# A change to a kernel

A Trainium2 kernel in Tile. Each change is traced through the code before it is run; then its result is given, and at the end why.

## The reference

~~~python
import jax, jax.numpy as jnp
from jax import lax
import numpy as np
D_MODEL = 1024
BATCH = 1
SEQ = 2048
DEPTH = 1
HGRN_KDIM = 128
HGRN_VDIM = 128
HGRN_HEADS = D_MODEL // HGRN_KDIM
HGRN_WIDTH = HGRN_HEADS * HGRN_KDIM
GLA_CHUNK = 64
SG_CHUNK = 128
SG_GROUP_CH = 128
SG_GROUPS = D_MODEL // SG_GROUP_CH
SG_WIDTH = SG_GROUPS * SG_GROUP_CH
IN_SPLITS = (HGRN_WIDTH, HGRN_WIDTH, HGRN_WIDTH, HGRN_WIDTH, HGRN_WIDTH,
             SG_WIDTH, SG_WIDTH, SG_WIDTH, D_MODEL, D_MODEL)
IN_WIDTH = 5 * HGRN_WIDTH + 3 * SG_WIDTH + 2 * D_MODEL
RMS_EPS = 1e-6
LN_EPS = 1e-5
LB_FLOOR = 1e-20
kernel_name = "hgrn2_spatial_gating_hybrid_encoder"
def _rmsnorm(x, w, eps=RMS_EPS):
    xf = x.astype(jnp.float32)
    y = xf * lax.rsqrt(jnp.mean(xf * xf, axis=-1, keepdims=True) + eps)
    return (y * w.astype(jnp.float32)).astype(x.dtype)
def _layernorm(x, w, b, eps=LN_EPS):
    xf = x.astype(jnp.float32)
    mu = jnp.mean(xf, axis=-1, keepdims=True)
    var = jnp.mean(jnp.square(xf - mu), axis=-1, keepdims=True)
    y = (xf - mu) * lax.rsqrt(var + eps)
    return (y * w.astype(jnp.float32) + b.astype(jnp.float32)).astype(x.dtype)
def _gla_chunked(q, k, v, log_f):
    b, h, s, dk = q.shape
    dv = v.shape[-1]
    n = s // GLA_CHUNK
    def to_chunks(t):
        return jnp.moveaxis(t.reshape(b, h, n, GLA_CHUNK, t.shape[-1]), 2, 0)
    qc, kc, vc = to_chunks(q), to_chunks(k), to_chunks(v)
    gc = jnp.cumsum(to_chunks(log_f), axis=-2)
    mask = jnp.tril(jnp.ones((GLA_CHUNK, GLA_CHUNK), dtype=bool))[:, :, None]
    def step(state, xs):
        qb, kb, vb, gb = xs
        diff = gb[..., :, None, :] - gb[..., None, :, :]
        decay = jnp.where(mask, jnp.exp(jnp.where(mask, diff, 0.0)), 0.0)
        attn = jnp.einsum('bhtd,bhsd,bhtsd->bhts', qb, kb, decay)
        o = jnp.einsum('bhts,bhsv->bhtv', attn, vb)
        o = o + jnp.einsum('bhtd,bhdv->bhtv', qb * jnp.exp(gb), state)
        g_last = gb[..., -1:, :]
        k_dec = kb * jnp.exp(g_last - gb)
        state = state * jnp.exp(g_last[..., 0, :])[..., None] + jnp.einsum('bhsd,bhsv->bhdv', k_dec, vb)
        return state, o
    state0 = jnp.zeros((b, h, dk, dv), jnp.float32)
    _, outs = lax.scan(step, state0, (qc, kc, vc, gc))
    return jnp.moveaxis(outs, 0, 2).reshape(b, h, s, dv)
def _hgrn2_forget(f_raw, lb):
    z = f_raw.astype(jnp.float32)
    k = (1.0 - lb) * jax.nn.sigmoid(-z)
    log_f = jnp.logaddexp(jnp.log(jnp.maximum(lb, LB_FLOOR)),
                          jnp.log1p(-lb) + jax.nn.log_sigmoid(z))
    return k, log_f
def _hgrn2_branch(q_raw, ffwd_raw, fbwd_raw, i_raw, g_raw, lb_fwd, lb_bwd, gnorm_w):
    b, s, _ = q_raw.shape
    def heads(t):
        return t.reshape(b, s, HGRN_HEADS, -1).transpose(0, 2, 1, 3).astype(jnp.float32)
    def flip(t):
        return jnp.flip(t, axis=2)
    q = heads(jax.nn.silu(q_raw)) * (HGRN_KDIM ** -0.5)
    v = heads(i_raw)
    k_f, g_f = _hgrn2_forget(ffwd_raw, lb_fwd)
    k_b, g_b = _hgrn2_forget(fbwd_raw, lb_bwd)
    o_fwd = _gla_chunked(q, heads(k_f), v, heads(g_f))
    o_bwd = flip(_gla_chunked(flip(q), flip(heads(k_b)), flip(v), flip(heads(g_b))))
    o = (o_fwd + o_bwd).transpose(0, 2, 1, 3)
    o = _rmsnorm(o, gnorm_w).reshape(b, s, HGRN_HEADS * HGRN_VDIM)
    return (o * jax.nn.silu(g_raw.astype(jnp.float32))).astype(q_raw.dtype)
def _spatial_gating_branch(u_raw, v_raw, g_raw, ln_w, ln_b, w_s, b_s):
    b, s, _ = u_raw.shape
    u = jax.nn.gelu(u_raw)
    v = _layernorm(jax.nn.gelu(v_raw), ln_w, ln_b)
    vc = v.reshape(b, s // SG_CHUNK, SG_CHUNK, SG_GROUPS, SG_GROUP_CH)
    mixed = jnp.einsum('gts,bnsgc->bntgc', w_s, vc) + b_s.T[None, None, :, :, None]
    return u * mixed.reshape(b, s, SG_WIDTH) * jax.nn.silu(g_raw)
def setup_inputs(seed: int = 0) -> dict:
    key = jax.random.key(seed)
    ks = jax.random.split(key, 16)
    f32 = jnp.float32
    x = jax.random.normal(ks[0], (BATCH, SEQ, D_MODEL), f32)
    norm_w = 1.0 + 0.05 * jax.random.normal(ks[1], (DEPTH, D_MODEL), f32)
    w_in = jax.random.normal(ks[2], (DEPTH, D_MODEL, IN_WIDTH), f32) * D_MODEL ** -0.5
    lower_bounds = 0.1 * jax.random.normal(ks[3], (DEPTH, 2, HGRN_WIDTH), f32)
    gnorm_w = 1.0 + 0.05 * jax.random.normal(ks[4], (DEPTH, HGRN_VDIM), f32)
    ln_w = 1.0 + 0.05 * jax.random.normal(ks[5], (DEPTH, SG_WIDTH), f32)
    ln_b = 0.02 * jax.random.normal(ks[6], (DEPTH, SG_WIDTH), f32)
    w_s = jax.random.normal(ks[7], (DEPTH, SG_GROUPS, SG_CHUNK, SG_CHUNK), f32) * SG_CHUNK ** -0.5
    b_s = 1.0 + 0.1 * jax.random.normal(ks[8], (DEPTH, SG_GROUPS, SG_CHUNK), f32)
    w_proj_a = jax.random.normal(ks[9], (DEPTH, HGRN_WIDTH, D_MODEL), f32) * HGRN_WIDTH ** -0.5
    w_proj_b = jax.random.normal(ks[10], (DEPTH, SG_WIDTH, D_MODEL), f32) * SG_WIDTH ** -0.5
    w_out = jax.random.normal(ks[11], (DEPTH, D_MODEL, D_MODEL), f32) * D_MODEL ** -0.5
    final_norm_w = 1.0 + 0.05 * jax.random.normal(ks[12], (D_MODEL,), f32)
    return {"x": x, "norm_w": norm_w, "w_in": w_in, "lower_bounds": lower_bounds,
            "gnorm_w": gnorm_w, "ln_w": ln_w, "ln_b": ln_b, "w_s": w_s, "b_s": b_s,
            "w_proj_a": w_proj_a, "w_proj_b": w_proj_b, "w_out": w_out,
            "final_norm_w": final_norm_w}
def reference(x, norm_w, w_in, lower_bounds, gnorm_w, ln_w, ln_b, w_s, b_s,
              w_proj_a, w_proj_b, w_out, final_norm_w):
    lb = jax.nn.softmax(lower_bounds.astype(jnp.float32), axis=0)
    lb = jnp.cumsum(lb, axis=0) - lb[0]
    split_points = []
    acc = 0
    for size in IN_SPLITS[:-1]:
        acc += size
        split_points.append(acc)
    for layer in range(DEPTH):
        h = _rmsnorm(x, norm_w[layer])
        proj = jnp.einsum('bsd,de->bse', h, w_in[layer])
        (q_raw, ffwd_raw, fbwd_raw, i_raw, ga_raw,
         u_raw, v_raw, gb_raw, ma_raw, mb_raw) = jnp.split(proj, split_points, axis=-1)
        y_a = _hgrn2_branch(q_raw, ffwd_raw, fbwd_raw, i_raw, ga_raw,
                            lb[layer, 0], lb[layer, 1], gnorm_w[layer])
        y_b = _spatial_gating_branch(u_raw, v_raw, gb_raw, ln_w[layer], ln_b[layer],
                                     w_s[layer], b_s[layer])
        merged = (jax.nn.sigmoid(ma_raw) * jnp.einsum('bsw,wd->bsd', y_a, w_proj_a[layer])
                  + jax.nn.sigmoid(mb_raw) * jnp.einsum('bsw,wd->bsd', y_b, w_proj_b[layer]))
        x = x + jnp.einsum('bsd,de->bse', merged, w_out[layer])
    return _rmsnorm(x, final_norm_w)
_drawn_inputs = setup_inputs
def setup_inputs(seed=0):
    import zlib
    import numpy as np
    out = dict(_drawn_inputs(seed))
    spreads = {}
    factors = {'gnorm_w': 3.749, 'ln_w': 5.637, 'ln_b': 26.586, 'b_s': 3.136}
    for name, (base, spread) in spreads.items():
        noise = np.random.default_rng([zlib.crc32(name.encode()), seed]).standard_normal(out[name].shape)
        drawn = base * np.exp(spread * noise) if base else spread * noise
        out[name] = __import__('jax').numpy.asarray(drawn.astype(out[name].dtype))
    for name, factor in factors.items():
        out[name] = (out[name] * factor).astype(out[name].dtype)
    return out
~~~

## The kernel

This version passes the check below. Parts that the changes do not touch are left out, as marked.

~~~python
from collections import deque
from contextlib import ExitStack
from functools import partial
import concourse.bass as bass
import concourse.tile as tile
from concourse import mybir
from concourse._compat import with_exitstack
from concourse.masks import make_identity, make_lower_triangular, make_upper_triangular
F32 = mybir.dt.float32
F16 = mybir.dt.float16
BF16 = mybir.dt.bfloat16
I32 = mybir.dt.int32
AF = mybir.ActivationFunctionType
ALU = mybir.AluOpType
AX = mybir.AxisListType
PSUM = bass.MemoryType.PSUM
DRAM = bass.MemoryType.DRAM
P = 128
T = 2048
D = 1024
KT = D // P
H = 8
NT = T // P
NSEG = 4
SEG = 512
U = 256
# ... lines 27 to 29 left out
C_Q, C_FF, C_FB, C_I, C_GA, C_U, C_V, C_GB, C_MA, C_MB = (1024 * i for i in range(10))
UP, DOWN = 2.0 ** 60, 2.0 ** -60
F_MIN = 1e-35
Q_MAX = 100.0
# ... lines 34 to 39 stand in the diff
        self.gen, self.rate, self.credit, self.done = gen, rate, 0.0, False
    def step(self):
        self.credit += self.rate
        while self.credit >= 1 and not self.done:
            self.credit -= 1
            self.advance()
    def advance(self):
        self.done = next(self.gen, self) is self
        return not self.done
    def drain(self):
        while not self.done:
            self.advance()
class Make:
    def __init__(self, tr, src, raw, n=None, scale=None, z=None):
        self.tr, self.nc, self.src, self.pool, self.n, self.z = tr, tr.nc, src, raw, n, z
        self.s, self.inv = scale or (None, None)
        self.lasting = False
        self.blocks, self.slots = {}, {}
    def load(self):
        self.raw = self.pool.tile([P, 2, 1024], F32, name="raw")
        self.src(self.raw)
    def square(self):
        ss = self.tr.sm.tile([P, 2], F32, name="wss2")
        junk = self.block(B11).rearrange("p i n -> p (i n)")
        for h in range(2):
            self.nc.scalar.activation(out=junk, in_=self.raw[:, h], func=AF.Square, accum_out=ss[:, h:h + 1])
        self.sb = self.tr.sm.tile([P, 2], BF16, name="wsb2")
        self.nc.scalar.activation(out=self.sb, in_=ss, func=AF.Copy)
    def scale(self):
        set_scale(self.tr, [self])
    def block(self, part):
        if part not in self.blocks:
# ... lines 72 to 77 stand in the diff
        return self.block(part)[:, i]
    def split(self, part, src):
        hi, lo = (self.out(i, part) for i in range(2))
        if len(src.shape) == 3:
            hi, lo = (o.rearrange("p (k n) -> p k n", n=src.shape[2]) for o in (hi, lo))
        self.nc.scalar.activation(out=hi, in_=src, func=AF.Copy, scale=self.s)
        self.nc.vector.scalar_tensor_tensor(out=lo, in0=src, scalar=self.s, in1=hi, op0=ALU.mult, op1=ALU.subtract)
    def sub(self, out, x, y, op=ALU.subtract):
        self.nc.vector.tensor_tensor(out=out, in0=x, in1=y, op=op)
    def steps(self):
        if self.z is not None:
            v = self.raw.rearrange("p h (i t) -> p h i t", i=2)
            a11, a21, a12, a22 = (v[:, h, i] for h in range(2) for i in range(2))
            def second():
                self.split(A22, a22)
                self.sub(a22, a21, a22, ALU.add)
                self.sub(a21, a11, a21)
            def fourth():
                self.sub(a11, a22, a11)
                self.split(S2, a11)
                self.split(A12, a12)
                self.sub(a12, a12, a11)
            return [lambda: self.split(A11, a11), second, lambda: self.split(S1, a22), fourth,
                    lambda: self.split(S4, a12), lambda: self.split(S3, a21)]
        v = self.raw.rearrange("p h (k c n) -> p h k c n", c=2, n=self.n)
        b11, b12, b21, b22 = (v[:, h, :, c] for h in range(2) for c in range(2))
        def first():
            self.split(B11, b11)
            self.sub(b11, b12, b11)
            self.sub(b12, b22, b12)
        def third():
            self.split(B22, b22)
            self.sub(b22, b22, b11)
        def fourth():
            self.split(T2, b22)
            self.split(B21, b21)
# ... lines 114 to 119 stand in the diff
    for m in makes:
        m.s, m.inv = s, inv
class Trunk:
    def __init__(self, ctx, tc, x, nw, w_in, lower_bounds, gnorm_w, ln_w, ln_b, wsT, bs,
# ... lines 124 to 126 left out
        self.nw, self.lower_bounds, self.gnorm_w = nw, lower_bounds, gnorm_w
        self.ln_w, self.ln_b, self.wsT_d, self.bs_d = ln_w, ln_b, wsT, bs
        self.w_proj_a, self.w_proj_b, self.w_out, self.fnw = w_proj_a, w_proj_b, w_out, fnw
        self.now, self.jobs, self.streams, self.tail, self.written = 0, {}, [], None, set()
# ... lines 131 to 136 stand in the diff
        if dt <= 0:
            f()
        else:
            self.jobs.setdefault(self.now + dt, []).append(f)
    def tick(self):
        self.now += 1
        for f in self.jobs.pop(self.now, ()):
            f()
        self.streams = [s for s in self.streams if not s.done]
        for s in self.streams:
            s.step()
    def product(self, g, part):
        next(g)
        self.passed += part
# ... lines 151 to 158 stand in the diff
        self.tail = g, part
    def flush_tail(self):
        if self.tail is not None:
            tail, self.tail = self.tail, None
            self.product(*tail)
    def add_blocks(self, pool, names):
        for n in names:
            self.free.append((pool, n))
    def take_block(self):
        pool, n = next(s for s in self.free if s[0] is not self.leaving)
# ... lines 169 to 172 left out
    def consts(self):
        nc, tc, ctx = self.nc, self.tc, self.ctx
        c = self.c = ctx.enter_context(tc.tile_pool(name="consts", bufs=1))
        self.sm = ctx.enter_context(tc.tile_pool(name="small", bufs=2))
# ... lines 177 to 179 left out
        self.ones = c.tile([P, P], F32, name="ones")
        nc.vector.memset(self.ones, 1.0)
# ... lines 182 to 185 left out
        self.isx = c.tile([P, 1], F32, name="isx")
        self.sx = c.tile([P, 1], F32, name="sx")
        self.fmin = c.tile([P, 4, 8], F32, name="fmin")
        nc.gpsimd.memset(self.fmin, 1.0)
        self.qss = c.tile([P, H * NSEG], F32, name="qss")
        self.yss = [[c.tile([P, 16], F32, name=f"yss_{i}_{p}") for p in range(2)] for i in range(3)]
# ... lines 192 to 202 stand in the diff
    def decays(self):
        nc, tc, c = self.nc, self.tc, self.c
        with tc.tile_pool(name="ctmp", bufs=1) as ct:
# ... lines 206 to 212 stand in the diff
            nc.vector.tensor_tensor(out=e, in0=e, in1=r, op=ALU.mult)
            nc.vector.tensor_tensor(out=e, in0=e, in1=e, op=ALU.subtract)
            self.fa = c.tile([P, 2, H], F32, name="fa")
            nc.vector.tensor_scalar(out=self.fa, in0=e, scalar1=LB_FLOOR, scalar2=None, op0=ALU.max)
            self.fb = c.tile([P, 2, H], F32, name="fb")
            nc.vector.tensor_scalar(out=self.fb, in0=e, scalar1=-1.0, scalar2=1.0, op0=ALU.mult, op1=ALU.add)
            self.fbu = c.tile([P, 2, H], F32, name="fbu")
            nc.vector.tensor_scalar(out=self.fbu, in0=self.fb, scalar1=UP, scalar2=None, op0=ALU.mult)
    def pow2(self, s, inv, ss, room=0):
# ... lines 222 to 226 left out
        nc.vector.tensor_scalar(out=inv, in0=t, scalar1=2.0 ** (64 - 15 + room), scalar2=None,
                                op0=ALU.mult)
        nc.vector.reciprocal(out=s, in_=inv)
    def scale(self, sums, names, bufs):
        nc, sm = self.nc, self.sm
        self.scaled = self.now
        pb = self.px.tile([P, SEG], F32, name="px")[:, 0:1]
        for i, sb in enumerate(sums):
            self.pin(nc.tensor.matmul(pb, self.ones16, sb, start=(i == 0), stop=(i == len(sums) - 1)))
        s = sm.tile([P, 1], F32, name=names[0], bufs=4)
        inv = sm.tile([P, 1], F32, name=names[1], bufs=bufs)
        self.pow2(s, inv, pb, room=1)
        return s, inv
    def rstd(self, ss, n):
        nc = self.nc
        r = self.sm.tile([P, 1], F32, name="rstd")
        self.pin(nc.gpsimd.tensor_scalar(out=ss, in0=ss, scalar1=1.0 / n, scalar2=RMS_EPS, op0=ALU.mult, op1=ALU.add))
        self.pin(nc.gpsimd.tensor_tensor(out=r, in0=ss, in1=self.mhalf, op=ALU.pow))
# ... lines 245 to 250 stand in the diff
        return xt
    def bank_a(self, n=None):
# ... lines 253 to 264 stand in the diff
            nc.scalar.activation(out=xz[:, :, :, SEG * S4 + c0:SEG * S4 + c0 + P],
                                 in_=xts[i].rearrange("p (a b t) -> p a b t", a=4, b=2), func=AF.Square, accum_out=ss)
            norm[i] = self.rstd(ss, D)
        def turn(i, h, bank):
# ... lines 269 to 275 stand in the diff
        def high(a, pt):
            nc.scalar.activation(out=part(0, a), in_=pt, func=AF.Copy, scale=self.sx)
        def low(a, pt):
            nc.vector.scalar_tensor_tensor(out=part(1, a), in0=pt, scalar=self.sx, in1=part(0, a),
                                           op0=ALU.mult, op1=ALU.subtract)
        def add(out, pt, y, op):
            nc.vector.scalar_tensor_tensor(out=out, in0=pt, scalar=self.sx, in1=y, op0=ALU.mult, op1=op)
        def put(a, src, by=1.0):
            hi, lo = (part(n, a) for n in range(2))
            nc.scalar.activation(out=hi, in_=src, func=AF.Copy, scale=by)
            if by == 1.0:
                nc.vector.tensor_tensor(out=lo, in0=src, in1=hi, op=ALU.subtract)
# ... lines 288 to 313 stand in the diff
        yield
        add(s2, p12, s2, ALU.add)
        put(S4, s2)
        put(S3, f21)
        yield
    def seven(self, mm, su, take, pre=None, width=SEG):
        def bank(kind):
            tags = self.rot[kind]
            tags.rotate()
            pool, tag = tags[0]
            return pool.tile([P, SEG], F32, name="bank", tag=tag, bufs=1)[:, 0:width]
        pre = pre or (lambda i, j: None)
        def copy(ps):
            t = self.zs.tile([P, SEG], F32, name="zs")[:, 0:width]
            self.nc.scalar.activation(out=t, in_=ps, func=AF.Copy, scale=su)
            return t
        pre(0, 1)
        a = bank("a")
        mm(a, 0, True)
        b = bank("b")
        first = (self.rot["b"][0], width) not in self.written
        self.written.update((self.rot["b"][0], w) for w in {U, width})
        if first:
            p1 = copy(a)
            yield
            mm(b, 3, True)
            take(0, 0, b, p1)
        else:
            self.nc.scalar.activation(out=b, in_=a, func=AF.Copy)
# ... lines 343 to 365 left out
        yield
    def mm12(self, ps, lhs, rhs, start):
        nc = self.nc
        for k in range(4):
            for n, (x, y) in enumerate(((0, 0), (0, 1), (1, 0))):
                nc.tensor.matmul(ps, lhs(x, k), rhs(y, k), start=start and not (k or n),
                                 stop=k == 3 and n == 2, skip_group_check=True)
    def release(self, makes, part):
        for m in makes:
            del m.blocks[part]
            self.free.append(m.slots.pop(part))
    def ch_group(self, p, m, su, take, last, pre=None):
        xz = self.XZ[p]
        def mm(ps, n, start):
            x, y = PRODUCTS[n]
            b = m.blocks[y]
            self.mm12(ps, lambda i, k: b[:, i, P * k:P * (k + 1)], lambda i, k: xz[:, k, i, SEG * x:SEG * (x + 1)],
# ... lines 383 to 385 left out
        return self.seven(mm, su, take, pre)
    def tok_group(self, p, t0, ts, ms, su, take, last):
        xz = self.XZ[p]
        def mm(ps, n, start):
            x, y = PRODUCTS[n]
            for sl in range(ts):
                c = SEG * x + P * (t0 + sl)
                self.mm12(ps[:, U * sl:U * (sl + 1)], lambda i, k: xz[:, k, i, c:c + P],
                          lambda i, k: ms[k // 2].blocks[y][:, i, U * (k % 2):U * (k % 2 + 1)], start and not sl)
# ... lines 395 to 400 stand in the diff
        return more
    def func(self, ps, su, more, func):
        v = self.value(ps, su, more)
# ... lines 404 to 406 left out
    def silu7(self, ps, su, more, by=1.0):
# ... lines 408 to 425 left out
    def unscale(self, inv, winv):
        su = self.sm.tile([P, 1], F32, name="su", bufs=8)
        self.nc.gpsimd.tensor_tensor(out=su, in0=inv, in1=winv, op=ALU.mult)
        return su
# ... lines 430 to 450 left out
    def z_scale(self, kind, p):
        nc, sm = self.nc, self.sm
        s1 = sm.tile([P, 1], F32, name="zss")
# ... lines 454 to 457 left out
    def plan_make(self, m):
        self.at(2, m.scale)
        def steps(a, b):
            for f in m.steps()[a:b]:
                f()
        for n in range(4):
            self.at(3 + n, partial(steps, *((0, 1), (1, 2), (2, 4), (4, 6))[n]))
    def plan_pair(self, ms, t0, load=True):
        for j, m in enumerate(ms):
            if load:
                self.at(t0 - 3, m.load)
            self.at(t0 + 1 + j, m.square)
        self.at(t0 + 4, lambda: set_scale(self, ms))
        def steps(n):
            for m in ms:
                m.steps()[n]()
        for n in range(6):
            self.at(t0 + 5 + n, partial(steps, n))
    def keep(self, kind, p, u, i, j, y, junk):
        nc = self.nc
        at = 4 * u + 2 * j + i
        nc.scalar.activation(out=junk, in_=y, func=AF.Square, accum_out=self.yss[kind][p][:, at:at + 1])
        nc.scalar.dma_start(out=self.y_d[kind][p][u][:, j, i], in_=y)
    def i_take(self, w, p, t0, ts, su):
        nc = self.nc
        def take(i, j, ps, more):
            t = self.value(ps, su, more)
            if t is None:
                t = self.zs.tile([P, SEG], F32, name="zs")[:, 0:U * ts]
                nc.scalar.activation(out=t, in_=ps, func=AF.Copy, scale=su)
            s, hp = 2 * p + i, 2 * w + j
            for hh in range(2):
                nc.sync.dma_start(out=self.vh_d[s][hp][:, hh, t0:t0 + ts, :],
                                  in_=t.rearrange("p (n h c) -> p h n c", n=ts, h=2)[:, hh])
            self.have.update(("v", hp, s, n) for n in range(t0, t0 + ts))
        return take
    def v_take(self, w, p, qa, su):
        nc, sm = self.nc, self.sm
        V = {}
        def take(i, j, ps, more):
            b = 2 * p + i
            if i not in V:
                V[i] = self.vp.tile([P, 2, SEG], F32, name="V", bufs=2), set()
            vt, got = V[i]
            got.add(j)
            v = self.value(ps, su, more)
            half = lambda z: z.rearrange("p (n c) -> p n c", n=2)
            nc.scalar.activation(out=vt[:, :, U * j:U * (j + 1)], in_=half(ps if v is None else v),
# ... lines 506 to 518 left out
            nc.gpsimd.tensor_scalar(out=r, in0=mv[:, :, 1], scalar1=LN_EPS, scalar2=1.0, op0=ALU.add, op1=ALU.mult)
# ... lines 520 to 522 left out
            def norm(t, n):
                nc.vector.tensor_scalar(out=t[:, n], in0=t[:, n], scalar1=mv[:, n, 0:1], scalar2=r[:, n:n + 1],
                                        op0=ALU.subtract, op1=ALU.mult)
            def mix(t, h, uu):
                u = 2 * h + uu
                ps = self.bank_a().rearrange("p (j n) t -> p j n t", j=2)
                for j in range(2):
                    for n in range(2):
# ... lines 531 to 548 stand in the diff
        R = dict(side="right", reuse_waits="tile")
        with ExitStack() as es:
            E = es.enter_context
            bka = E(tc.tile_pool(name="bk_a", bufs=1, **R))
            self.add_blocks(bka, [f"a{n}" for n in range(17)])
            self.add_blocks(self.bk, [f"b{n}" for n in range(10)])
# ... lines 555 to 586 stand in the diff
                            if n in (2, 3) and t < 3:
# ... lines 588 to 612 stand in the diff
            self.vp = E(tc.tile_pool(name="vp", bufs=1, **R))
            self.bst = self.vp.tile([P, NT, 2, 6], F32, name="bst")
            nc.sync.dma_start(out=self.lnw, in_=self.ln_w)
            nc.sync.dma_start(out=self.lnb, in_=self.ln_b)
            nc.sync.dma_start(out=self.gw, in_=self.gnorm_w)
            for w in range(2):
                su = self.unscale(V[w][0].inv, self.isx)
                if w == 0:
                    self.plan_pair(V[1], 12)
                for n in range(4):
                    p, qa = n // 2, n % 2
                    if w and n == 2:
                        self.leaving = bka
                        self.at(2, self.units[0].load)
                        self.at(5, self.units[0].square)
                    if w and n == 3:
                        self.plan_make(self.units[0])
                    if not w and n in (1, 2):
                        self.at(2, partial(self.mixing_bias, n - 1))
                    self.play(self.tok_group(p, 2 * qa, 2, V[w], su, self.v_take(w, p, qa, su), n == 3))
            self.flush_tail()
            while self.jobs:
# ... lines 635 to 652 left out
    def z_group(self, name, p, u, m, su, last):
        nc = self.nc
        def take(i, j, ps, more):
# ... lines 656 to 677 left out
    def gate_group(self, name, p, u, m, su, last):
# ... lines 679 to 684 left out
        def take(i, j, ps, more):
            if name == "u":
                t = self.func(ps, su, more, AF.Gelu_apprx_tanh)
                nc.vector.tensor_tensor(out=t, in0=t, in1=y[i, j], op=ALU.mult)
                nc.sync.dma_start(out=self.yu_d[p][u][:, j, i], in_=t)
            elif name == "gb":
                sg = self.silu7(ps, su, more)
                nc.vector.tensor_tensor(out=sg, in0=sg, in1=y[i, j], op=ALU.mult)
                self.keep(0, p, u, i, j, sg, y[i, j])
            elif name == "ga":
                nc.sync.dma_start(out=self.sg_d[name][p][u][:, j, i], in_=self.silu7(ps, su, more))
                self.have.add(("ga", p, u, i, j))
            else:
                nc.scalar.dma_start(out=self.sg_d[name][p][u][:, j, i], in_=self.func(ps, su, more, AF.Sigmoid))
# ... lines 699 to 701 left out
        su = self.su[name, u]
# ... lines 703 to 734 left out
    def gla(self):
        nc = self.nc
        order = [(h, d, s) for h in range(H) for d in range(2)
                 for s in (range(NSEG) if d == 0 else range(NSEG - 1, -1, -1))]
        ops, scores, states, loaded = {}, {}, {}, {}
        def load(k):
            if k >= len(order):
                return
            h, d, s = order[k]
            assert ("q", h, s) in self.have and ("f", d, h, s) in self.have, (h, d, s)
            fz = self.gl.tile([P, SEG + 2], F32, name="fz")
            nc.sync.dma_start(out=fz[:, 1:SEG + 1], in_=self.f_d[d][h][s])
            kk, q = (self.gl.tile([P, SEG], F32, name=n) for n in ("gk", "gq"))
            nc.sync.dma_start(out=kk, in_=self.k_d[d][h][s])
            nc.sync.dma_start(out=q, in_=self.q_d[h][s])
            loaded[k] = fz, kk, q
# ... lines 751 to 757 left out
                at = self.gat.tile([P, 4, P], F32, name="at")
# ... lines 759 to 792 left out
    def gla_operands(self, h, d, s, fz, kk, q):
# ... lines 794 to 807 left out
        first, last = (0, 1) if d == 0 else (1, 0)
# ... lines 809 to 833 left out
        blocks = lambda t: t.rearrange("p (n b c) -> p n b c", b=2, c=64)
# ... lines 835 to 865 left out
            at = self.gat.tile([P, 4, P], F32, name="at")
# ... lines 867 to 873 left out
    def gla_states(self, d, ks, e4, v, st):
        nc = self.nc
        pu = self.pk.tile([P, 4, P], F32, name="pu", tag="g")
        order = range(4) if d == 0 else range(3, -1, -1)
# ... lines 878 to 890 left out
    def gla_outputs(self, h, d, s, at, q0, v, states):
        nc, sm = self.nc, self.sm
        po = self.pk.tile([P, 4, P], F32, name="po", tag="g")
        order = range(4) if d == 0 else range(3, -1, -1)
# ... lines 895 to 913 left out
        def square(n):
            nc.scalar.activation(out=po[:, n, :], in_=o[:, n, :], func=AF.Square, accum_out=r[:, n:n + 1])
# ... lines 916 to 920 left out
        def norm():
# ... lines 922 to 932 left out
    def turn(self, p, u, i, j, o, sg, pool, tag):
        nc = self.nc
        pt = pool.tile([P, 4, P], F32, name="pt", tag=tag)
        for c in range(4):
            self.pin(nc.tensor.transpose(pt[:, c, :], o[:, c, :], self.ident))
        y = o.rearrange("p n t -> p (n t)")
        nc.vector.scalar_tensor_tensor(out=y, in0=pt.rearrange("p n t -> p (n t)"), scalar=self.gw, in1=sg,
                                       op0=ALU.mult, op1=ALU.mult)
        self.keep(1, p, u, i, j, y, sg)
    def turn_all(self):
        with self.tc.tile_pool(name="x_o", bufs=2, side="right") as pool:
# ... lines 944 to 970 left out
    def out_squares(self):
# ... lines 972 to 982 left out
        s1 = sm.tile([P, 1], F32, name="zss")
# ... lines 984 to 989 left out
    def load_kept(self, e):
        d, m = self.kept[e]
        for n in (0, 1, 2, 5, 3, 4, 6):
            part = PRODUCTS[n][1]
            yield lambda part=part: self.nc.sync.dma_start(out=m.block(part), in_=d[:, :, SEG * part:SEG * (part + 1)])
    def branch(self, kind, p, u, m, last):
        nc = self.nc
        xz = self.XZ[p]
        su = self.unscale(self.zscale[kind, p][1], m.inv)
        gate = self.sg_d[("mb", "ma")[kind]]
        def load(d, i, j):
            got = self.zs.tile([P, SEG], F32, name="zs")
            nc.sync.dma_start(out=got, in_=d[p][u][:, j, i])
            return got
# ... lines 1004 to 1006 left out
        def take(i, j, ps, more):
            g, o = got.pop((i, j))
            if more is None:
                nc.vector.scalar_tensor_tensor(out=g, in0=ps, scalar=su, in1=g, op0=ALU.mult, op1=ALU.mult)
            else:
                self.value(ps, su, more)
                nc.vector.tensor_tensor(out=g, in0=more, in1=g, op=ALU.mult)
            if kind:
                nc.vector.tensor_tensor(out=g, in0=g, in1=o, op=ALU.add)
                self.keep(2, p, u, i, j, g, o)
            else:
                nc.sync.dma_start(out=self.mb_d[p][u][:, j, i], in_=g)
# ... lines 1019 to 1026 left out
    def output(self, p, t, W):
        nc, sm = self.nc, self.sm
        xz = self.XZ[p]
        su = self.unscale(self.zscale[2, p][1], W[0].inv)
        row = lambda i: slice(SEG * (2 * p + i) + P * t, SEG * (2 * p + i) + P * (t + 1))
# ... lines 1032 to 1037 left out
        def take(i, j, ps, more):
# ... lines 1039 to 1052 left out
            def norm(h):
# ... lines 1054 to 1063 left out
    def final(self):
        order = ((0, 0), (0, 1), (1, 0), (1, 1), (2, 0), (2, 1))
        names = ("wb", "wa", "wo")
        for n, (kind, p) in enumerate(order):
            if n + 1 < len(order):
# ... lines 1069 to 1074 left out
                def steps(k, a, b, zm=zm):
                    for f in zm[k].steps()[a:b]:
                        f()
            for u in range(4):
                if n + 1 < len(order):
# ... lines 1080 to 1084 left out
                    t0 = 4 - u
# ... lines 1086 to 1108 left out
        pc = self.px.tile([P, SEG], F32, name="px")[0:1, 0:1]
# ... lines 1110 to 1113 left out
    def exact(self):
# ... lines 1115 to 1139 left out
        with ExitStack() as es:
# ... lines 1141 to 1144 left out
            for d in range(2):
                nc.vector.memset(S, 0.0)
                with tc.For_i(0, NT, 1) as it:
# ... lines 1148 to 1155 left out
                    for n in range(P):
# ... lines 1157 to 1165 left out
                        row = t.tile([1, H, P], F32, name="row", bufs=2)
                        o_row = self.o_d[bass.ds(c, 1), :, n, :]
                        for g in range(2):
                            po = self.px.tile([P, 4, P], F32, name="px")[0:1]
# ... lines 1170 to 1187 left out
    def run(self):
# ... lines 1189 to 1199 left out
        def blocks(name):
# ... lines 1201 to 1206 left out
        self.XZ = [xzp.tile([P, 4, 2, 7 * SEG], F16, name="xz", tag=f"xz{p}") for p in range(2)]
        self.rt, self.bk = left("rt", 2), left("bk", 1)
        self.pq = ctx.enter_context(tc.tile_pool(name="p_q", bufs=1, space=PSUM, reuse_waits="tile"))
        self.rot = {k: deque((self.pq, f"q{k}{n}") for n in range(2 if k == "a" else 1)) for k in "abd"}
        self.px = ctx.enter_context(tc.tile_pool(name="p_x", bufs=1, space=PSUM, reuse_waits="tile"))
# ... lines 1212 to 1217 left out
        self.su = {}
# ... lines 1219 to 1312 left out
    def z_first(self):
# ... lines 1314 to 1318 left out
        def steps(k, a, b):
            for f in zm[k].steps()[a:b]:
                f()
# ... lines 1322 to 1329 left out
_OUT = (T, D)
def kernel(**inputs):
# ... lines 1332 to 1352 left out
    for name, a in lay:
        a = np.ascontiguousarray(a)
        arrays[f"in_{name}_dram"] = a
        args.append(nc.dram_tensor(f"in_{name}_dram", a.shape, mybir.dt.from_np(a.dtype), kind="ExternalInput").ap())
    args.append(nc.dram_tensor("out_0_dram", _OUT, F32, kind="ExternalOutput").ap())
# ... lines 1358 to 1361 left out
~~~

## The check

Each version is built for the chip and then run in the instruction-level simulator with its race detector on. The run must end, and the outputs must be finite and agree with the reference within bounds. A version can fail by a data race, a semaphore race, a deadlock, NaN or inf, wrong values, a read of memory that it has not written, or a refusal by the build. The simulator fills memory that was never written with NaN and refuses most reads of bytes that still belong to an earlier tile. Tile gives a tile its slot at its first write; tiles of one tag take their slots in the order in which the code first writes them, while other ready work may be reordered; a deadlock over slots is found when the kernel is built.

## Change 1, to the kernel above

~~~diff
--- before.py
+++ after.py
@@ -34,6 +34,9 @@
 URGENT = 300
 EXP_MASK = 0x7F800000
 A11, S1, A12, A22, S3, S2, S4 = B11, T1, B21, B22, T2, T3, T4 = range(7)
+B12 = 7
+PLAIN = ((0, 0, (A11, B11), (A12, B21)), (0, 1, (A11, B12), (A12, B22)),
+         (1, 1, (A22, B22), (7, B12)), (1, 0, (7, B11), (A22, B21)))
 PRODUCTS = ((A11, B11), (S1, T1), (S2, T2), (A12, B21), (S3, T3), (S4, B22), (A22, T4))
 class Stream:
     def __init__(self, gen, rate):
@@ -72,6 +75,8 @@
             self.blocks[part], self.slots[part] = self.tr.take_block()
         return self.blocks[part]
     def out(self, i, part):
+        if part == B12:
+            return self.b12[:, i]
         if self.z is not None:
             tile_, k = self.z
             return tile_[:, k, i, SEG * part:SEG * (part + 1)]
@@ -114,6 +119,24 @@
             self.sub(b21, b21, b22)
         return [first, lambda: self.split(T1, b11), third, fourth,
                 lambda: self.split(T3, b12), lambda: self.split(T4, b21)]
+    def four(self):
+        v = self.raw.rearrange("p h (k c n) -> p h k c n", c=2, n=self.n)
+        return [partial(self.split, part, v[:, h, :, c])
+                for part, h, c in ((B11, 0, 0), (B21, 1, 0), (B12, 0, 1), (B22, 1, 1))]
+    def sums(self):
+        v = self.raw.rearrange("p h (k c n) -> p h k c n", c=2, n=self.n)
+        b11, b12, b21, b22 = (v[:, h, :, c] for h in range(2) for c in range(2))
+        def first():
+            self.sub(b11, b12, b11)
+            self.split(T1, b11)
+            self.sub(b12, b12, b22)
+        def second():
+            self.sub(b22, b22, b11)
+            self.split(T2, b22)
+        def fourth():
+            self.sub(b21, b21, b22)
+            self.split(T4, b21)
+        return [first, second, lambda: self.split(T3, b12), fourth]
 def set_scale(tr, makes):
     names, bufs = (("ws7", "winvk"), 8) if makes[0].lasting else (("ws7", "winv7"), 4)
     s, inv = tr.scale([m.sb[:, i:i + 1] for m in makes for i in range(2)], names, bufs)
@@ -131,6 +154,11 @@
         self.passed, self.pan = 0.0, 0
         self.scaled = 0
         self.free, self.leaving, self.have, self.kept, self.zscale = deque(), None, set(), {}, {}
+    def behind(self, ins, other):
+        self.tc.add_manual_dep(ins, other.name, mybir.DependencyInfo(
+            mybir.DependencyClass.NoSync, mybir.DependencyReason.DATA), reason="order")
+    def traced(self):
+        return len(self.nc.cur_bb.bb.instructions)
     def pin(self, ins):
         self.tc.keep_in_program_order(ins)
     def at(self, dt, f):
@@ -151,8 +179,8 @@
         if self.passed >= 1:
             self.passed -= 1
             self.tick()
-    def play(self, g, part=1.0):
-        for n in range(6):
+    def play(self, g, part=1.0, products=7):
+        for n in range(products - 1):
             if n == 2:
                 self.flush_tail()
             self.product(g, part)
@@ -192,11 +220,20 @@
         self.wss = c.tile([P, 8], F32, name="wss_out")
         self.gw = c.tile([P, 1], F32, name="gw")
         self.lnw, self.lnb = (c.tile([P, KT], F32, name=n) for n in ("lnw", "lnb"))
-    def scale_x(self):
+    def norm_weight(self, row):
         nc = self.nc
         t = self.sm.tile([P, 1], F32, name="nwm", bufs=1)
-        nc.vector.tensor_reduce(out=t, in_=self.nwb, op=ALU.max, axis=AX.X, apply_absolute_value=True)
-        nc.vector.tensor_scalar(out=t, in0=t, scalar1=1e-30, scalar2=2.0 ** -7, op0=ALU.max, op1=ALU.mult)
+        nc.vector.tensor_reduce(out=t[0:1], in_=row, op=ALU.max, axis=AX.X, apply_absolute_value=True)
+        pbs = [self.bank_a(h).rearrange("p k t -> p (k t)") for h in range(2)]
+        def spread(h):
+            self.pin(nc.tensor.matmul(pbs[h], self.ones[0:1, :], row[:, SEG * h:SEG * (h + 1)], start=True, stop=True))
+        spread(0)
+        big = self.px.tile([P, SEG], F32, name="px")[:, 0:1]
+        self.pin(nc.tensor.matmul(big, self.ones[0:1, :], t[0:1], start=True, stop=True))
+        spread(1)
+        for h in range(2):
+            nc.vector.tensor_copy(out=self.nwb[:, SEG * h:SEG * (h + 1)], in_=pbs[h])
+        nc.vector.tensor_scalar(out=t, in0=big, scalar1=1e-30, scalar2=2.0 ** -7, op0=ALU.max, op1=ALU.mult)
         nc.vector.tensor_scalar(out=self.isx.bitcast(I32), in0=t.bitcast(I32), scalar1=EXP_MASK, scalar2=None,
                                 op0=ALU.bitwise_and)
         nc.vector.reciprocal(out=self.sx, in_=self.isx)
@@ -206,7 +243,9 @@
             lbt = ct.tile([P, 2, H], F32, name="lbt")
             nc.sync.dma_start(out=lbt, in_=self.lower_bounds)
             e = ct.tile([P, 2, H], F32, name="lbe")
+            n = self.traced()
             nc.vector.tensor_tensor(out=e, in0=lbt, in1=lbt, op=ALU.subtract)
+            self.behind(self.nc.cur_bb.bb.instructions[n], self.mixed)
             nc.scalar.activation(out=e, in_=e, func=AF.Exp)
             r = ct.tile([P, 2, H], F32, name="lbr")
             nc.vector.reciprocal(out=r, in_=e)
@@ -245,6 +284,9 @@
         return r
     def x_view(self, n):
         return self.XZ[1].rearrange("p k i n -> p (k i n)")[:, 2048 * n:2048 * (n + 1)].bitcast(F32)
+    def aside(self, n, shape, **kw):
+        v = self.XZ[1].rearrange("p k i n -> p (k i n)")[:, 1024 * (16 + n):1024 * (17 + n)]
+        return v.rearrange(shape, i=2, **kw)
     def x_load(self, p, t, i):
         xt = self.x_view(2 * t + i) if p == 0 else self.xp.tile([P, D], F32, name="xt", bufs=2)
         self.nc.sync.dma_start(out=xt, in_=self.x[((2 * p + i) * 4 + t) * P:((2 * p + i) * 4 + t + 1) * P, :])
@@ -253,12 +295,12 @@
         if n is None:
             n = self.pan = (self.pan + 1) % 3
         return self.pa.tile([P, 4, P], F32, name="pa", tag=f"pa{n}", bufs=1)
-    def x_pair(self, p, t, xts, behind=None):
+    def x_pair(self, p, t, xts, banks=None):
         nc, sm = self.nc, self.sm
         xz, c0 = self.XZ[p], t * P
         part = lambda n, a: xz[:, :, n, SEG * a + c0:SEG * a + c0 + P]
-        xf = self.xp.tile([P, 3, 4, P], F32, name="xf")
-        f21, s1, s2 = (xf[:, n] for n in range(3))
+        xf = self.xp.tile([P, 2, 4, P], F32, name="xf", bufs=2)
+        f21, s1 = (xf[:, n] for n in range(2))
         norm = {}
         def square(i):
             ss = sm.tile([P, 1], F32, name="xss", tag="ss")
@@ -269,7 +311,7 @@
             if h == 0:
                 nc.vector.scalar_tensor_tensor(out=xts[i], in0=xts[i], scalar=norm[i], in1=self.nwb,
                                                op0=ALU.mult, op1=ALU.mult)
-            pt = self.bank_a(bank)
+            pt = bank
             for k in range(4):
                 nc.tensor.transpose(pt[:, k, :], xts[i][:, (2 * k + h) * P:(2 * k + h + 1) * P], self.ident)
             return pt
@@ -288,26 +330,42 @@
             else:
                 nc.vector.scalar_tensor_tensor(out=lo, in0=src, scalar=by, in1=hi, op0=ALU.mult, op1=ALU.subtract)
         square(0)
-        yield
-        p11 = turn(0, 0, 0)
-        if behind:
-            behind()
+        if banks:
+            yield
+            square(1)
+        yield
+        p11 = turn(0, 0, banks[0]() if banks else self.bank_a(0))
         high(A11, p11)
-        square(1)
+        if not banks:
+            square(1)
         low(A11, p11)
         yield
-        p12 = turn(0, 1, 1)
+        p12 = turn(0, 1, banks[1]() if banks else self.bank_a(1))
         high(A12, p12)
         low(A12, p12)
-        p21 = turn(1, 0, 2)
+        if banks:
+            yield
+        p21 = turn(1, 0, self.bank_a(2))
         nc.scalar.activation(out=f21, in_=p21, func=AF.Copy, scale=self.sx)
-        yield
-        p22 = turn(1, 1, 2)
-        add(s1, p22, f21, ALU.add)
+        if banks:
+            hi, lo = (self.a21[t][:, i] for i in range(2))
+            nc.scalar.activation(out=hi, in_=f21, func=AF.Copy)
+            nc.vector.tensor_tensor(out=lo, in0=f21, in1=hi, op=ALU.subtract)
+        yield
+        p22 = turn(1, 1, self.bank_a(2))
+        if not banks:
+            add(s1, p22, f21, ALU.add)
         high(A22, p22)
-        put(S1, s1)
+        if not banks:
+            put(S1, s1)
         low(A22, p22)
-        yield
+        if banks:
+            add(s1, p22, f21, ALU.add)
+            yield
+            put(S1, s1)
+        else:
+            yield
+        s2 = self.xp.tile([P, 4, P], F32, name="xs")
         add(s2, p11, s1, ALU.subtract)
         add(f21, p11, f21, ALU.subtract)
         put(S2, s2, -1.0)
@@ -395,6 +453,24 @@
             if last:
                 self.release(ms, y)
         return self.seven(mm, su, take, width=U * ts)
+    def tok_plain(self, p, t0, ts, ms, su, take):
+        xz = self.XZ[p]
+        def lhs(x, t):
+            c = SEG * x + P * t
+            return (lambda i, k: self.a21[t][:, i, k]) if x == 7 else (lambda i, k: xz[:, k, i, c:c + P])
+        def rhs(y):
+            return lambda i, k: (ms[k // 2].b12 if y == B12 else ms[k // 2].blocks[y])[:, i, U * (k % 2):U * (k % 2 + 1)]
+        for i, j, *two in PLAIN:
+            tags = self.rot["a"]
+            tags.rotate()
+            pool, tag = tags[0]
+            ps = pool.tile([P, SEG], F32, name="bank", tag=tag, bufs=1)[:, 0:U * ts]
+            for n, (x, y) in enumerate(two):
+                for sl in range(ts):
+                    self.mm12(ps[:, U * sl:U * (sl + 1)], lhs(x, t0 + sl), rhs(y), not (n or sl))
+                if n:
+                    take(i, j, ps, None)
+                yield
     def value(self, ps, su, more):
         if more is not None:
             self.nc.vector.scalar_tensor_tensor(out=more, in0=ps, scalar=su, in1=more, op0=ALU.mult, op1=ALU.add)
@@ -531,18 +607,20 @@
                         self.pin(nc.tensor.matmul(ps[:, j, n], t[:, n, P * (2 * uu + j):P * (2 * uu + j + 1)],
                                                   self.wsT[:, 2 * u + j, :], start=True, stop=True))
                 y = self.zs.tile([P, 2, 2, P], F32, name="zs")
+                first = self.traced()
                 for j in range(2):
                     g = 2 * u + j
                     nc.vector.scalar_tensor_tensor(
                         out=y[:, j], in0=ps[:, j], scalar=self.lnw[:, g:g + 1],
                         in1=self.bsb[:, g, :].unsqueeze(1).to_broadcast([P, 2, P]), op0=ALU.mult, op1=ALU.add)
+                self.mixed = self.nc.cur_bb.bb.instructions[first]
                 nc.sync.dma_start(out=self.yu_d[p][u][:, :, i, U * qa:U * (qa + 1)],
                                   in_=y.rearrange("p j n t -> p j (n t)"))
             for n, (t, h) in enumerate(((vt, 1), (v0, 0))):
                 for c in range(2):
-                    self.at(1 + 2 * n + c, partial(norm, t, c))
+                    self.at(2 + 2 * n + c, partial(norm, t, c))
                 for uu in range(2):
-                    self.at(4 + 2 * n + uu, partial(mix, t, h, uu))
+                    self.at(5 + 2 * n + uu, partial(mix, t, h, uu))
         return take
     def stage_a(self):
         nc, tc = self.nc, self.tc
@@ -555,32 +633,47 @@
             I, V = ([self.pair_make(self.w_in, c + SEG * w) for w in range(2)] for c in (C_I, C_V))
             with tc.tile_pool(name="xp", bufs=1, **R) as self.xp:
                 self.add_blocks(self.xp, ["x0"])
-                xts = {(0, 0, 0): self.x_load(0, 0, 0)}
+                row = self.xp.tile([P, D], F32, name="xt", bufs=2)[0:1]
+                nc.sync.dma_start(out=row, in_=self.nw.rearrange("(o n) -> o n", o=1))
                 self.nwb = self.xp.tile([P, D], F32, name="nwb")
-                nc.sync.dma_start(out=self.nwb, in_=self.nw.partition_broadcast(P))
-                xts[0, 0, 1] = self.x_load(0, 0, 1)
+                xts = {(0, 0, i): self.x_load(0, 0, i) for i in range(2)}
                 for m in I[0]:
                     m.load()
                 for t in range(1, 4):
                     for i in range(2):
                         xts[0, t, i] = self.x_load(0, t, i)
-                pairs = [self.x_pair(0, t, [xts[0, t, i] for i in range(2)], None if t else self.scale_x)
-                         for t in range(4)]
-                wsteps = [m.square for m in I[0]] + [lambda: set_scale(self, I[0])]
-                wsteps += [lambda m=m, n=n: m.steps()[n]() for n in range(6) for m in I[0]]
-                for k in (0, 1, 1, 1, 2, 2):
-                    next(pairs[0])
-                    for f in wsteps[:k]:
-                        f()
-                    del wsteps[:k]
-                for f in wsteps:
-                    f()
-                for m in I[1]:
-                    m.load()
+                self.norm_weight(row)
+                self.a21 = [self.aside(t, "p (i k t) -> p i k t", k=4) for t in range(3)]
+                for n, m in enumerate(I[0] + I[1]):
+                    m.b12 = self.aside(3 + n, "p (i n) -> p i n")
+                held = lambda kind: self.pq.tile([P, 4, P], F32, name="bank", tag=f"q{kind}0", bufs=1)
+                own = [partial(self.bank_a, n) for n in range(2)]
+                banks = [own, [partial(held, kind) for kind in "bd"], own, None]
+                X = [self.x_pair(0, t, [xts[0, t, i] for i in range(2)], banks[t]) for t in range(4)]
+                def four(w, n):
+                    for m in I[w]:
+                        m.four()[n]()
+                def sums(w, n):
+                    for m in I[w]:
+                        m.sums()[n]()
+                def raws(w):
+                    for m in I[w]:
+                        m.load()
+                x = lambda t: next(X[t])
+                for _ in range(2):
+                    x(0)
+                for m in I[0]:
+                    m.square()
+                set_scale(self, I[0])
+                x(0), x(0), four(0, 0), four(0, 1), x(0), four(0, 2), x(0), four(0, 3)
+                x(1), x(1)
+                raws(1)
+                us = [self.unscale(I[0][0].inv, self.isx), None]
+                ahead = []
+                def x_ahead():
+                    ahead.extend(self.x_load(1, 0, i) for i in range(2))
                 def more_x():
-                    xts = [self.x_load(1, 0, i) for i in range(2)]
-                    for t in (2, 3):
-                        yield from pairs[t]
+                    xts = ahead
                     for t in range(4):
                         later = []
                         for n, _ in enumerate(self.x_pair(1, t, xts)):
@@ -588,25 +681,34 @@
                                 later.append(self.x_load(1, t + 1, n - 2))
                             yield
                         xts = later
-                def one_x():
-                    yield from pairs[1]
-                xs = Stream(more_x(), 36 / 27)
-                self.streams.append(Stream(one_x(), 2.0))
-                self.at(8, lambda: self.streams.append(xs))
-                self.plan_pair(I[1], -1, False)
-                us = [self.unscale(I[0][0].inv, self.isx), None]
-                seq = [(0, 0, 0, 1), (0, 0, 1, 1), (1, 0, 0, 2), (0, 0, 2, 1), (0, 0, 3, 1), (1, 0, 2, 2),
-                       (1, 1, 0, 2), (1, 1, 2, 2), (0, 1, 0, 2), (0, 1, 2, 2)]
+                xs = Stream(more_x(), 24 / 17)
+                f = partial
+                for dt, jobs in ((1, [f(x, 1)]), (2, [f(x, 1)]), (3, [f(x, 1), f(x, 1)]),
+                                 (4, [f(x, 0), *(m.square for m in I[1])]), (5, [f(x, 0), f(set_scale, self, I[1])]),
+                                 (6, [f(four, 1, 0), f(four, 1, 1)]), (7, [f(four, 1, 2), f(four, 1, 3)]),
+                                 (8, [f(x, 2), f(x, 2)]), (9, [f(raws, 0), f(x, 2)]), (10, [x_ahead, f(x, 2)]),
+                                 (11, [f(x, 2)]), (12, [f(x, 2), f(x, 1)]), (13, [f(x, 1), f(sums, 0, 0)]),
+                                 (14, [f(sums, 0, 1)]), (15, [f(sums, 0, 2)]), (16, [f(sums, 0, 3)]),
+                                 (17, [f(raws, 1), f(x, 2), f(x, 3)]), (18, [f(x, 2), f(x, 3)]),
+                                 (19, [f(x, 3)]), (20, [f(x, 3)]), (21, [f(x, 3)]),
+                                 (22, [f(x, 3), f(sums, 1, 0)]), (23, [f(sums, 1, 1)]),
+                                 (24, [f(sums, 1, 2), lambda: self.streams.append(xs)]), (26, [f(sums, 1, 3)])):
+                    for job in jobs:
+                        self.at(dt, job)
+                seq = [(0, 0, 0, 1), (0, 0, 1, 1), (1, 0, 0, 2), (0, 0, 2, 1), (1, 0, 2, 1), (0, 0, 3, 1), (1, 0, 3, 1),
+                       (1, 1, 0, 1), (0, 1, 0, 1), (1, 1, 1, 1), (1, 1, 2, 2), (0, 1, 1, 1), (0, 1, 2, 2)]
                 for n, (w, p, t0, ts) in enumerate(seq):
                     if n == 2:
                         us[1] = self.unscale(I[1][0].inv, self.isx)
-                    if n == 7:
+                    if n == 10:
                         xs.drain()
                         self.leaving = self.xp
-                    if n == 8:
-                        self.plan_pair(V[0], 3)
-                    self.play(self.tok_group(p, t0, ts, I[w], us[w], self.i_take(w, p, t0, ts, us[w]),
-                                             (p, t0) == (1, 2)), ts / 2)
+                        self.plan_pair(V[0], 2)
+                    take = self.i_take(w, p, t0, ts, us[w])
+                    if n < 5:
+                        self.play(self.tok_plain(p, t0, ts, I[w], us[w], take), ts / 2, 8)
+                    else:
+                        self.play(self.tok_group(p, t0, ts, I[w], us[w], take, (p, t0) == (1, 2)), ts / 2)
                 self.drop_blocks(self.xp)
                 self.leaving = None
             self.mixing(es)
~~~

### Trace

1. The diff, hunk by hunk.
- Constants `B12 = 7` and `PLAIN`, a table of four quadrant sums.
- `out`: part 7 goes to `self.b12`.
- `four` splits raw quadrants unchanged; `sums` forms T1 to T4 from raw.
- `behind`, `traced`: manual NoSync edges.
- `play` gets `products`.
- `norm_weight` replaces `scale_x`: matmuls into `pa0`, `pa1`, `px`, writes `nwb`, `isx`, `sx`.
- `decays`: first subtract ordered behind `self.mixed`.
- `aside`: views of `XZ[1]`, elements 1024·(16+n) onward.
- `x_pair`: `xf` has 2 slices, `bufs=2`; new tag `xs`; banks passed in; writes `a21[t]`.
- `tok_plain`: eight products per group into the `qa` banks.
- `v_take`: records `mixed`; norm and mix move one tick later.
- `stage_a`: `row` in tag `xt`; new job table, new `seq`; banks `qb0`, `qd0` lent to X[1].

2. Algebra. A21 has no slot in `xz`, so code 7 on the left means `a21`. C11 = A11·B11 + A12·B21, C12 = A11·B12 + A12·B22, C22 = A22·B22 + A21·B12, C21 = A21·B11 + A22·B21. All four are right. Old `steps`: T1 = b12−b11, T2 = b22−T1, T3 = b22−b12, T4 = b21−T2, with `put(S3, f21)` holding A11−A21 and `put(S2, s2, -1.0)`. New `sums`: `sub(b11, b12, b11)` gives T1; `sub(b22, b22, b11)` gives T2; `sub(b21, b21, b22)` gives T4. But `self.sub(b12, b12, b22)` gives b12−b22, while the passing `first` has `self.sub(b12, b22, b12)`, which is b22−b12. `lambda: self.split(T3, b12)` therefore stores −T3. Is the sign made up elsewhere? S3 = `add(f21, p11, f21, ALU.subtract)` = A11−A21 is unchanged, `PRODUCTS` still pairs `(S3, T3)`, and `seven` is untouched by the diff. Product 4 flips sign for every `tok_group` on I[0] and I[1], that is seq entries 5 to 12. In the Winograd scheme S3·T3 enters C21 and C22, so half of the i projection of those token tiles is off by 2·S3·T3, a quantity as large as the result. Those values go to `vh_d` and into the whole HGRN branch. Finite and wrong.

3. Tick clock. `product` adds `part`; `play` runs products−1 products plus the previous tail. Entry 0: 7×0.5 = 3.5, tick 3. Entry 1: 4 more, 7.5, tick 7. Entry 2 (part 1): products 8.5, 9.5, tail 10, then to 15. Entry 3: 15.5, 16, tail 17, to 19.5. Entry 4: to 23.5. Entry 5 (7 products): 24, 24.5, 25 tail, to 27. Entry 6: to 30.5.

4. Readiness of x parts. With banks, yields fall after square 0, square 1, A11, A12, a21, A22 (call 6), S1 (call 7), S2 block, S3/S4. The yield layout: calls 1, 2 squares, 3 A11, 4 A12, 5 a21, 6 A22, then `put(S1)` runs into the s2 block up to the next yield (7), S4 and S3 (8). X[0]: six calls before play, 7 and 8 at ticks 4, 5. X[1]: two before, ticks 1, 2, 3, 3 give six by tick 3, before entry 1 starts at 3.5; 7 and 8 at 12, 13. X[2]: ticks 8, 8, 9, 10, 11, 12 give six; entry 3 starts at 15; 7, 8 at 17, 18. X[3] without banks has six yields: ticks 17 to 22, ready for entry 5 at 23.5. Entries 0 to 4 use t = 0, 1, 2 only, and `a21` has three members.

5. Weights. `four(0, 0..3)` precede play. I[1]: squares at 4, scale at 5, `four` at 6 and 7; entry 2 starts after tick 7 and `us[1]` reads `inv` set at 5. Raw pool: `self.rt = left("rt", 2)` appears to hold two slots, so `raws(1)` replaces I[0] raws after `four(0, 3)`, `raws(0)` at 9 reloads, `sums(0)` runs 13 to 16, `raws(1)` at 17, `sums(1)` at 22, 23, 24, 26. `self.raw` is re-read at each `sums()` call, so the fresh tile is used. Entry 5 uses w=0, ready at 16. Entry 6 (w=1) starts at 27, after T4 at 26. `m.square` writes junk into block B11 before `four` splits it, in program order.

6. Aliasing in `XZ[1]`. Flat layout: 4·2·3584 = 28672 elements; index (k·2+i)·3584 + SEG·a + 128t. `x_view(n)` covers 0 to 16384. `aside(0..6)` covers 16384 to 23552. These do not overlap. `x_pair(1, t)` writes into this span, since k=2 starts at 14336. The stream starts at tick 24: jobs run first, then `s.step()` with credit 1.41 gives one advance: square into S4 columns, which touch (k·2+i)·3584 + 3072 onwards, for k=2, i=0: 17408 to 17536, inside `a21[1]`, dead since entry 2. Does entry 4's tail still read the asides? Its last product is C21's second term, `(A22, B21)`, from `xz` and blocks; the last `a21[2]` read is product 7, traced before 23.5, and `b12` in product 6. Correction on order: PLAIN row 3 is `(A22,B22),(7,B12)`, row 4 `(7,B11),(A22,B21)`; the tail is indeed `(A22,B21)`. The `x_view` tiles 6, 7 are read by X[3] turns at ticks 18 to 20, before 24. All accesses are on one tile, so Tile orders the overwrites after the reads.

7. p=1 readiness. Rate 24/17 from tick 24: six advances by tick 28 (7.06), twelve by tick 32 (12.7). Entry 7 (p=1, t=0) starts at 30.5; entry 8 at 34; entry 9 (t=1) at 37.5. `xs.drain()` precedes entry 10. All parts are traced before use.

8. Slots. Tag `xf`, 2 slots: the tile is first written at `f21` (call 5) and last read at call 8. X0 holds from before play to tick 5, X1 from 3 to 13, X2 from 11 to 18, X3 from 19. At most two live. Tag `xs`, 1 slot: X0 4–5, X1 12–13, X2 17–18, X3 21–22, no overlap. Tag `xt`: `row` is released after `norm_weight`; `x_ahead` takes two at tick 10. Banks: X0 holds `pa0`, `pa1` until ticks 4, 5; X1 uses `qb0`, `qd0` until 13, unused by `tok_plain`, which only rotates `rot["a"]`; X2 takes `pa0` at 9 until 17, where `f(x, 2)` precedes `f(x, 3)`; X3 takes `pa0` at 18, `pa1` at 19 after X2's call 8 at 18. `pa2`: `p22` is consumed by `add(s1, ...)` inside call 6. No cycle among these.

9. PSUM bits. `tok_plain` starts only on `not (n or sl)`; sl=1 columns find bits cleared by that first matmul and overwrite, the idiom of the Trainium skill page PSUM — Partial Sum Buffer. `seven` seeds `b` by ScalarE only after `written` records a matmul there; `written` is untouched by X1's transposes, and the first `tok_group` takes the `first` branch.

10. `norm_weight`: fp32 matmuls with K=1, N=512 fill one bank each; `big` is one column. `t[0:1]` is written before it is read, and full `t` is written from `big`. `sx` is written before `high(A11)`. Where `decays` is called relative to `v_take` is left out, so `self.mixed` cannot be checked.

11. Weighing. The swapped operands in `self.sub(b12, b12, b22)` negate T3 on every schedule and corrupt the i projection in entries 5 to 12. The slot, alias and readiness checks close on printed lines. A build refusal from `behind` or space is possible but not shown. The forecast is a run that ends with finite, wrong values.

Verdict before the run: it gives wrong values (chance of passing: 3 in 100).

### Result

The version gave wrong values.

~~~text
output 0 (1, 2048, 1024): relative error 4.264e-01 (under 2e-2 is asked for); farthest at (0, 1686, 800): 1.6508644819259644 for -2.5789237022399902
~~~

## Trying a fix

Step 2 found this fault: the negated T3 from `self.sub(b12, b12, b22)` in `sums`. The relative error 4.264e-01 is finite and large; row 1686, the farthest, lies in segment 3, an i=1 row of p=1, which product `(S3, T3)` enters. The operands need exchanging.

~~~diff
--- before.py
+++ after.py
@@ -130,5 +130,5 @@
             self.sub(b11, b12, b11)
             self.split(T1, b11)
-            self.sub(b12, b12, b22)
+            self.sub(b12, b22, b12)
         def second():
             self.sub(b22, b22, b11)
~~~

The patched line forms b22 - b12, as the passing `first` does, from a freshly loaded raw and before `second` overwrites b22. T1, T2 and T4 already match. The output aliases the second input instead of the first, as in the passing version, and the patch adds no tile, slot or instruction. The build and the race detector already let the schedule through; the remaining risk is a smaller value fault that the wrong sign hid. Chance of passing: 94 in 100.

The patched version passed the check.

The run confirms that one line was the whole fault for this check: values are within bounds, and no race, slot or build fault shows behind it. The chip was not tried. The patch cures the sign and gives nothing up. That `(S3, T3)` enters the i=1 rows was likely, not shown: those lines of `seven` are left out.

## Why change 1 failed

The rule comes from the code: each right operand must carry the sign that its partner in `PRODUCTS` expects. Before the change, `steps` formed T3 by `self.sub(b12, b22, b12)`, and `sub(out, x, y)` computes x−y; that operand order protected the product. The error is arithmetic, so a chip would give wrong values too (not run).

The trace in hindsight. Step 2 decided it. One count in step 6 is right but incomplete: "for k=2, i=0: 17408 to 17536". `square` writes the S4 columns of `xz` for every k and both i, so it touches two ranges in the asides: 17408 to 17536, and 5·3584 + 3072 = 20992 to 21120, inside `aside(4)`, the `b12` of the second member of `I[0]`, last read in entry 3; the conclusion stands. Step 4's first list counts a yield after `put(S1)` that the code does not have; the layout given after it, eight calls, is the right one, and the later steps use that. Step 2's C21 and C22, step 5's two raw slots and step 10's `self.mixed` rested on left-out lines, so step 11's "close on printed lines" claims too much for the raw slots. The patched version passing settles the doubts on `behind`, space and `self.mixed` for the build and the simulator.

To carry over. When a change rewrites the in-place sums of a seven-product matmul scheme in a new order, derive each operand symbolically from `sub(out, x, y)` and compare its sign with the old code and with the partner it meets in the product table.
